# A change to a kernel

A Trainium2 kernel in raw Bass. Each change is traced through the code before it is run; then its result is given, and at the end why.

## The inputs

From the reference program:

~~~python
D_MODEL = 1024
BATCH = 1
SEQ = 1024
DEPTH = 1
CHUNK = 64
Q_BLOCK = 128
MEM_LEN = 256
NORM_EPS = 1e-6
MIX_WIDTH = D_MODEL
MLA_WIDTH = MIX_WIDTH // 2
RWKV_WIDTH = MIX_WIDTH - MLA_WIDTH
MLA_HEADS = 8
MLA_V_DIM = MLA_WIDTH // MLA_HEADS
MLA_NOPE_DIM = MLA_V_DIM
MLA_ROPE_DIM = MLA_NOPE_DIM // 2
MLA_Q_RANK = 3 * D_MODEL // 16
MLA_KV_RANK = D_MODEL // 8
ROPE_THETA = 10000.0
RWKV_HEAD = 64
RWKV_HEADS = RWKV_WIDTH // RWKV_HEAD
DECAY_RANK = 32
ICL_RANK = 32
GATE_RANK = 96
VRES_RANK = 32
GN_EPS = 64e-5
CA_HEADS = 4
CA_HEAD_DIM = D_MODEL // CA_HEADS
D_FF = 4 * D_MODEL
MLA_COLS = MLA_Q_RANK + MLA_KV_RANK + MLA_ROPE_DIM
RWKV_COLS0 = 3 * RWKV_WIDTH + DECAY_RANK + ICL_RANK + GATE_RANK
RWKV_COLS = RWKV_COLS0 + VRES_RANK
IN_COLS0 = MLA_COLS + RWKV_COLS0
IN_COLS = MLA_COLS + RWKV_COLS
kernel_name = "hybrid_mla_rwkv7_stream_encoder"
~~~

The reference program's inputs, by name, type and shape:

~~~text
x: float32 [1, 1024, 1024]
mem: float32 [1, 256, 1024]
positions: int32 [1, 1024]
mix_norm: float32 [1, 1024]
w_in_first: float32 [1024, 2048]
w_in_rest: float32 [0, 1024, 2080]
shift_mu_first: float32 [1696]
shift_mu_rest: float32 [0, 1728]
mla_q_norm: float32 [1, 192]
mla_w_uq: float32 [1, 192, 768]
mla_kv_norm: float32 [1, 128]
mla_w_ukv: float32 [1, 128, 1024]
mla_out_norm: float32 [1, 512]
rwkv_w0: float32 [1, 512]
rwkv_w2: float32 [1, 32, 512]
rwkv_a0: float32 [1, 512]
rwkv_a2: float32 [1, 32, 512]
rwkv_g2: float32 [1, 96, 512]
rwkv_v0: float32 [0, 512]
rwkv_v2: float32 [0, 32, 512]
rwkv_k_k: float32 [1, 512]
rwkv_k_a: float32 [1, 512]
rwkv_r_k: float32 [1, 8, 64]
rwkv_ln_w: float32 [1, 512]
rwkv_ln_b: float32 [1, 512]
w_out: float32 [1, 1024, 1024]
ca_norm: float32 [1, 1024]
mem_norm: float32 [1024]
ca_wq: float32 [1, 1024, 1024]
ca_wkv: float32 [1, 1024, 2048]
ca_wo: float32 [1, 1024, 1024]
mlp_norm: float32 [1, 1024]
mlp_w_up: float32 [1, 1024, 4096]
mlp_w_down: float32 [1, 4096, 1024]
final_norm: float32 [1024]
~~~

## The kernel

This version passes the check below. Parts that the changes do not touch are left out, as marked.

~~~python
from contextlib import ExitStack
import math
import numpy as np
import concourse.bass as bass
from concourse import mybir
F32 = mybir.dt.float32
F32R = mybir.dt.float32r
I32 = mybir.dt.int32
ACT = mybir.ActivationFunctionType
ALU = mybir.AluOpType
AX_X = mybir.AxisListType.X
P = 128
D = 1024
S = 1024
# ... lines 15 to 18 left out
CH = 64
NC = S // CH
HD = 64
# ... lines 22 to 25 left out
PAD = BLK * (CH + 1)
MLA_HEADS = 8
PAIRS = 4
# ... lines 29 to 37 left out
T_CQ, T_CQWA, T_CKV, T_GK, T_R, T_K, T_V = 0, 1, 2, 3, 4, 8, 12
# ... lines 39 to 42 left out
C_ID, C_MS, C_ML, C_BQ, C_SEL, C_E1, C_E2, C_BO, C_BM, C_RA, C_RB = (
# ... lines 44 to 46 left out
NCON = 1942
SPARE = 1280
# ... lines 49 to 62 left out
def constants():
# ... lines 64 to 66 left out
    same = part // CH == free // CH
    row, col = i[:, None] % CH, np.arange(CH)[None, :]
    c[:, C_ID:C_ID + P] = np.eye(P)
    for n in range(3):
        c[:, C_MS + CH * n:C_MS + CH * n + CH] = (row < col) if n == 1 else (row <= col)
    c[:, C_ML:C_ML + CH] = col < row
    for n in range(LEVELS):
        m = BLK << n
        c[:, C_BQ + CH * n:C_BQ + CH * n + CH] = (
            (row // (2 * m) == col // (2 * m)) & (row % (2 * m) < m) & (col % (2 * m) >= m))
    for h in range(2):
        c[:, C_SEL + CH * h:C_SEL + CH * h + CH] = part == col + HD * h
    c[:, C_CV:C_CV + P] = np.eye(P) - same / HD
    r = np.arange(ROPE)
    half = ROPE // 2
# ... lines 82 to 93 left out
    c[0, C_RA:C_RA + P] = i < CH
    c[0, C_RB:C_RB + P] = np.where(i >= CH, -1e30, 0.0)
# ... lines 96 to 105 left out
    plan, left, u, half, owed = {}, 24, FILL, 1, 0
# ... lines 107 to 121 left out
        self.sem, self.names, self.n = semaphore, names, len(names)
# ... lines 123 to 125 left out
    def at(self, name, turn=0):
        return (turn + 1) * self.n + self.pos[name]
    def one(self, name):
        assert self.names[self.next % self.n] == name, (self.names[self.next % self.n], name)
        self.next += 1
        return 1
def build(nc, x_t, mem_t, pos, wall, vecs, con_d, headw, wv_d, lora_d, out_t):
    with ExitStack() as ctx:
# ... lines 134 to 151 left out
        con, con_r = overlay(("con", [P, NCON + SPARE], F32), ("con_r", [P, NCON + SPARE], F32R))
# ... lines 153 to 164 left out
        ident = con[:, C_ID:C_ID + P]
        PS = ctx.enter_context(nc.psum_tensor("PS", [P, 8, HALF], F32))
        def two(b):
            return PS[:, b:b + 2, :].rearrange("p a n -> p (a n)")
        def win(w):
            return slice(P * w, P * w + P)
# ... lines 171 to 186 left out
        cq_upper = con[HD:P, NCON + 512:NCON + 1024]
# ... lines 188 to 191 left out
        rAR = [sa[:, 2048 * n:2048 * n + 2048].rearrange("p (w a t) -> p w a t", w=NW, a=2) for n in range(2)]
        rB, rBh, rKh = ([place(b + n) for n in range(2)] for b in (4, 6, 8))
# ... lines 194 to 198 left out
        rAL = [hs_[:, t:t + S].rearrange("p (w h n) -> p w h n", w=NW, h=2) for t in (0, 3072)]
# ... lines 200 to 207 left out
        lora_g = [con[:, NCON + P * n:NCON + P * n + P] for n in range(2)]
# ... lines 209 to 213 left out
        def chunks_in_dram(k, c):
            return matrices[k].rearrange("(c m b) n -> c m (b n)", c=2, b=CH // BLK)[c, :, 0:CH * CH].rearrange(
                "m (p n) -> p m n", n=CH)
        def blocks_in_dram(k):
            return matrices[k][:, 0:BLK * CH].rearrange("p (i n) -> p i n", n=CH)[:, :, 0:BLK]
        def chunk(c):
            return slice(CH * c, CH * c + CH)
# ... lines 221 to 225 left out
        mem_rs = con[:, NCON + 256:NCON + 512]
# ... lines 227 to 246 left out
        a_stored, a_blocks_loaded, x_blocks_stored = sem("a_stored"), sem("a_blocks_loaded"), sem("x_blocks_stored")
# ... lines 248 to 288 left out
        first_half, second_half = slice(0, HALF), slice(HALF, S)
        spare = [con[:, C_MS + HALF * k:C_MS + HALF * k + HALF] for k in range(6)]
# ... lines 291 to 384 left out
        for h in range(MLA_HEADS):
            p, last = h // 2 - 1, h == MLA_HEADS - 1
            for q in range(NW):
# ... lines 388 to 390 left out
                if p >= 0 and h % 2:
                    m_pe += [f"sp{p}_0", f"sp{p}_1"] * (q == 0)
                    m_dve += [f"ot{p}_0", f"ot{p}_1"] * (q == 1)
# ... lines 394 to 403 left out
        m_dve += [f"s2{p}", f"vr{p}", f"ot{p}_0", f"ot{p}_1"]
        m_pe += [f"sm{p}", f"sp{p}_0", f"sp{p}_1"]
        def o_banks(p):
            return (3, 1, 3) if p < PAIRS - 1 else (6, 6, 6)
        M_PE, M_ACT, M_DVE, M_POOL = (Steps(sem("mla_pe"), m_pe), Steps(sem("mla_act"), m_act),
# ... lines 409 to 412 left out
        P_PE = Steps(sem("prep_pe"), each(["lw0", "lw1", "la0", "la1", "ks0", "ks1", "al0", "al1", "al2", "al3",
                                           "rk0", "rk1"]))
        P_ACT = Steps(sem("prep_act"), each(["tw0", "tw1", "ta0", "ta1", "kksq", "kl0", "kl1", "W", "kf", "Wi", "wt0", "wt1", "afirst"]))
        P_DVE = Steps(sem("prep_dve"), each(
# ... lines 417 to 419 left out
        O_PE = Steps(sem("post_pe"), each(["vs0", "vs1", "lg0", "lg1"]))
# ... lines 421 to 439 left out
                    c = 4 * g + k
                    if c < NC - 1:
                        l_dve += [f"st{p}_{c}"]
                    l_pe += ([f"y{p}_{c}", f"st{p}_{c}"] if k == 0 else
                             [f"st{p}_{c}", f"y{p}_{c}"] if c < NC - 1 else [f"y{p}_{c}"])
                    if more:
                        doubling = [f"{'qz'[k % 2]}{k // 2}_{v}" for v in nx]
                        l_pe += doubling + [f"sc{nx[k]}" if k < 2 else f"tok{nx[k - 2]}"]
                        l_dve += doubling
                    if more and k < 2:
                        l_dve += [f"sc{nx[k]}"]
                    if k == 3:
                        l_act += [f"y{p}_{g}"]
                    if more and k >= 2:
                        l_act += [f"{x}{nx[k - 2]}" for x in ("ag", "bk", "vz")]
                if more:
                    l_pe += [f"akv{v}" for v in nx]
                    l_act += [f"akv{v}" for v in nx]
        L_PE, L_ACT, L_DVE, L_POOL = (Steps(sem("loop_pe"), l_pe), Steps(sem("loop_act"), l_act),
                                      Steps(sem("loop_dve"), l_dve), Steps(sem("loop_pool"), l_pool))
        def following(p, g, k):
            return (p, 2 * g + 2 + k) if g < NW // 2 - 1 else (p + 1, k)
        def places(g, k):
            return range(11 * g + 7 + 2 * k, 11 * g + 9 + 2 * k)
        def place_of(p, s):
            return (p, s) if s < SLOTS else (p + 1, s - SLOTS)
        def beside_heads(h, q):
            i = 9 * (h - BESIDE) + q
            if h < BESIDE:
# ... lines 469 to 475 stand in the diff
                                             + ([f"o{g // 2 - 1}_{g % 2}"] if g >= 2 else [])
                                             + ([f"t{g}"] if g < CA_STEPS else [])])
        C_ACT = Steps(sem("ca_act"), [x for g in range(CA_STEPS) for x in
                                      [f"e{g}"] + ([f"h{g // 2 - 2}"] if g % 2 == 0 and g >= 4 else [])]
                      + [f"h{CA_STEPS // 2 - 2}", f"h{CA_STEPS // 2 - 1}"])
        C_DVE = Steps(sem("ca_dve"), ["m0", "b0"] + [x for g in range(CA_STEPS) for x in
                                                     ([f"c{g - 1}"] if g else []) + [f"r{g}", f"p{g}"]
                                                     + ([f"m{g + 1}", f"b{g + 1}"] if g < CA_STEPS - 1 else [])
]
                      + [f"c{CA_STEPS - 1}"])
        STEPS = (MP_ACT, MP_DVE, MP_PE, M_PE, M_ACT, M_DVE, M_POOL, P_PE, P_ACT, P_DVE, P_POOL, O_PE, O_ACT, O_DVE,
                 L_PE, L_ACT, L_DVE, L_POOL, C_PE, C_ACT, C_DVE, W_SUM, X_SUM, EV)
        block = ctx.enter_context(nc.Block())
        @block.sync
        def _(sp):
            def weights(u0, n):
                with sp.Fori(0, n // 2) as i:
                    for k in range(2):
                        sp.wait_ge(w_split, 2 * i + (u0 + k + 1))
                        sp.dma_start(wraw[:, k, :], wall[bass.ds(2 * i + (u0 + k), 1)].rearrange(
                            "a p n -> (a p) n")).then_inc(raw_loaded[k], 16)
            sp.dma_start(vec[:, :], vecs).then_inc(vec_loaded, 16)
            for kt in range(KT):
                if kt in FIRST_WEIGHTS:
                    u = FIRST_WEIGHTS.index(kt)
                    sp.dma_start(wraw[:, u, :], wall[U_IN + u]).then_inc(raw_loaded[u], 16)
                sp.dma_start(H[:, kt, :], x_t[kt]).then_inc(x_loaded[kt], 16)
            sp.dma_start(con[:, 0:NCON], con_d).then_inc(con_loaded, 16)
            weights(U_IN + 2, 2)
# ... lines 505 to 513 left out
                sp.dma_start(wv_sb, wv_d[:, P * p:P * p + P]).then_inc(wv_loaded, 16)
            def weight(u):
                sp.wait_ge(w_split, u + 1)
                sp.dma_start(wraw[:, u % 2, :], wall[u]).then_inc(raw_loaded[u % 2], 16)
            def store_o(p):
                sp.wait_ge(M_DVE.sem, M_DVE.at(f"ot{p}_1", -1))
                sp.dma_start(o_dram[p], o_stage[:, :]).then_inc(o_stored, 16)
            sp.wait_ge(xn_ready, KT)
            sp.wait_ge(sq_ready, KT)
            sp.dma_start(posi, pos.broadcast_to([P, S])).then_inc(pos_loaded, 16)
            head_weights(0)
            for u in range(4, 11):
                weight(u)
            head_weights(1)
            for u in range(11, 15):
                weight(u)
            head_weights(2)
            store_o(0)
            weight(15)
            store_o(1)
            head_weights(3)
            def lora_first(n):
                if n >= 1:
                    sp.wait_ge(P_PE.sem, P_PE.at(f"la1_{n - 1}", -1))
                else:
                    sp.wait_ge(acc_ready, U_OUT + 2)
                sp.dma_start(lora_wa, lora_d[n, :, 0:2 * P]).then_inc(lora_loaded, 16)
            def lora_gate(m):
                if m >= 2:
                    sp.wait_ge(O_PE.sem, O_PE.at(f"lg1_{m - 2}", -1))
# ... lines 544 to 550 stand in the diff
                                     ).then_inc(a_stored, 16)
                sp.wait_ge(a_stored, 64 * (n + 1))
                sp.dma_start(bA, blocks_in_dram(0)).then_inc(a_blocks_loaded, 16)
            def inverse(n):
                if n + 1 < PAIRS:
                    lora_first(n + 1)
                sp.wait_ge(P_DVE.sem, P_DVE.at(f"xt_{n}", -1))
                sp.dma_start(blocks_in_dram(1), bX).then_inc(x_blocks_stored, 16)
                sp.dma_start(blocks_in_dram(2), bXT).then_inc(x_blocks_stored, 16)
                sp.wait_ge(x_blocks_stored, 32 * (n + 1))
                if n >= 2:
                    sp.wait_ge(L_PE.sem, L_PE.at(f"pg{n - 2}_{NW - 1}", -1))
                if n == 0:
                    sp.wait_ge(M_PE.sem, M_PE.at(f"s{MLA_HEADS - 1}_{NW - 1}", -1))
                for half in range(2):
                    for k in range(2):
                        for c in range(2):
                            sp.dma_start(rXX[n % 2][chunk(c), k, 4 * half:4 * half + 4].rearrange("p w h n -> p (w h) n"),
                                         chunks_in_dram(1 + k, c)[:, 8 * half:8 * half + 8]).then_inc(xx_loaded[half], 16)
            lora_first(0)
            lora_gate(0)
            store_o(2)
            blocks(0)
            inverse(0)
            sp.wait_ge(o_stored, 16 * (PAIRS - 1))
            for p in range(PAIRS):
                if p < PAIRS - 1:
                    blocks(p + 1)
                    inverse(p + 1)
# ... lines 580 to 657 left out
        def _(pool):
# ... lines 659 to 674 left out
            def pair_norm(p):
                pool.wait_ge(M_DVE.sem, M_DVE.at(f"o{2 * p + 1}_3", -1))
# ... lines 677 to 679 left out
                pool.wait_ge(M_DVE.sem, M_DVE.at(f"vr{p}", -1))
                nc.gpsimd.tensor_tensor(mFac, mSq, con[:, C_NH:C_NH + 16], ALU.pow).then_inc(
                    M_POOL.sem, M_POOL.one(f"pw{p}"))
            def prep(n, s):
                i = n % 2
                wt = rW.rearrange("p (c t) -> p c t", c=NC)[:, :, CH - 1:CH].broadcast_to([P, NC, CH])
                if s == 17:
# ... lines 687 to 689 left out
                    nc.gpsimd.tensor_tensor(rAR[i][:, :, 1, :], proj[:, T_R + n, :].rearrange("p (w t) -> p w t", w=NW),
                                            rW.rearrange("p (w t) -> p w t", w=NW),
                                            ALU.mult).then_inc(P_POOL.sem, P_POOL.one(f"rt_{n}"))
                if s == 22:
                    pool.wait_ge(P_DVE.sem, P_DVE.at(f"rk_{n}", -1))
# ... lines 695 to 697 left out
                if s == 22:
                    nc.gpsimd.tensor_tensor(rBh[i].rearrange("p (c t) -> p c t", c=NC),
                                            rB[i].rearrange("p (c t) -> p c t", c=NC), wt,
# ... lines 701 to 713 left out
            for p in range(PAIRS):
# ... lines 715 to 717 left out
                if p == PAIRS - 2:
# ... lines 719 to 721 left out
                    nc.gpsimd.memset(step[:, 0:S:CH], 0.0).then_inc(step_made, 1)
                    for s in range(SLOTS):
                        prep(0, s)
            for p in range(PAIRS):
                for g in range(NW // 2):
                    for k in range(2):
# ... lines 728 to 735 left out
                        nc.gpsimd.tensor_tensor(
                            rDg[0:HD, 256 * i:256 * i + 256].rearrange("p (c h n) -> p c h n", c=2, h=2),
                            ident[0:HD, 0:HD].rearrange("p (a b n) -> p a b n", a=1, b=1).broadcast_to([HD, 2, 2, HD]),
                            rWT[p % 2][:, 2 * w:2 * w + 2].rearrange("p c (h n) -> p c h n", n=1).broadcast_to(
# ... lines 740 to 776 left out
        def _(pe):
# ... lines 778 to 796 left out
            def norm_sum(n, bank=4):
# ... lines 798 to 801 left out
                for w in range(NW):
                    last = nc.tensor.matmul(PS[:, bank, w:w + 1], ssum[:, win(w)], con[:, C_ONE:C_ONE + 1],
                                            start=True, stop=True)
                last.then_inc(nsum_ready, 1)
            def norm_spread(n, bank=4):
                pe.wait_ge(rstd_ready, n)
                for w in range(NW):
                    last = nc.tensor.matmul(PS[:, bank + w // 4, P * (w % 4):P * (w % 4) + P],
                                            small[:, 16 + w:17 + w].broadcast_to([P, P]), ident,
# ... lines 811 to 818 left out
            def keep_busy(bank, n, source=con):
# ... lines 820 to 825 left out
            for half in range(2):
                nc.tensor.matmul(PS[:, 4 + half, :], step[:, 1:2].broadcast_to([P, P]),
# ... lines 828 to 857 left out
            ones = con[:, C_ONE:C_ONE + 1].broadcast_to([P, P])
            for half in range(2):
                hs = slice(HALF * half, HALF * half + HALF)
                last = nc.tensor.matmul(PS[:, half, :], ones, mP[0][:, hs], start=True, stop=True)
            last.then_inc(MP_PE.sem, MP_PE.one("skv"))
            for half in range(2):
                hs = slice(HALF * half, HALF * half + HALF)
                nc.tensor.matmul(PS[:, 4 + half, :], ones, mQ[:, hs], start=True, stop=False)
                last = nc.tensor.matmul(PS[:, 4 + half, :], con[0:HD, C_ONE:C_ONE + 1].broadcast_to([HD, P]),
# ... lines 867 to 871 left out
            for half in range(2):
                hs = slice(HALF * half, HALF * half + HALF)
                nc.tensor.matmul(PS[:, half, :], con[96:P, C_E1:C_E1 + P], proj[96:P, T_GK, hs], start=True, stop=True)
                last = nc.tensor.matmul(PS[:, 2 + half, :], con[96:P, C_E2:C_E2 + P], proj[96:P, T_GK, hs],
# ... lines 876 to 880 left out
            def halves(k):
                return slice(HALF * k, HALF * k + HALF)
            def m_at(st, name):
                pe.wait_ge(st.sem, st.at(name, -1))
# ... lines 885 to 908 left out
            def value_proj(p):
# ... lines 910 to 912 left out
                for w in range(NW):
                    last = nc.tensor.matmul(PS[:, 4 + w // 4, P * (w % 4):P * (w % 4) + P], proj[:, T_CKV, win(w)], wv_sb,
                                            start=True, stop=True)
                last.then_inc(M_PE.sem, M_PE.one(f"vp{p}"))
            def mla_scores(h, q):
                if q == 0:
                    m_at(M_DVE, f"q{h}")
# ... lines 920 to 922 left out
                if q in (4, 5) and h % 2 and h >= 3:
                    m_at(M_DVE, f"ot{h // 2 - 1}_{q - 4}")
                if q == 5 and h % 2 == 0 and h >= 2:
                    m_at(M_DVE, f"vr{h // 2 - 1}")
                b = 2 * (q % 2)
                for part in range(q // 4 + 1):
                    n = min(HALF, P * (q + 1) - HALF * part)
                    nc.tensor.matmul(PS[:, b + part, 0:n], mQ[:, win(q)], mK[:, HALF * part:HALF * part + n],
# ... lines 931 to 933 left out
            def mla_turn(h, q):
# ... lines 935 to 943 left out
                for k in range(q + 1):
                    last = nc.tensor.transpose(PS[:, 4 + k // 4, P * (k % 4):P * (k % 4) + P], mP[q % 2][:, win(k)], ident)
                last.then_inc(M_PE.sem, M_PE.one(f"t{h}_{q}"))
            def mla_values(h, q):
                m_at(M_ACT, f"t{h}_{q}")
                j, hd = q // 2, h % 2
                if j >= 1:
                    m_at(M_DVE, f"o{h}_{j - 1}")
                elif h >= 1:
                    m_at(M_DVE, f"o{h - 1}_3")
                else:
                    pe.wait_ge(half_free, FILL - 4)
                own, other = (slice(HD * n, HD * n + HD) for n in (hd, 1 - hd))
                at = slice(P * (q % 2), P * (q % 2) + P)
                if q == 0:
                    for rows, cols in ((slice(0, HD), own), (slice(HD, P), other)):
                        last = nc.tensor.matmul(PS[cols, 6, at], mV[rows, 0, HD * hd:HD * hd + HD], mPT[0][rows, 0:P],
                                                start=True, stop=True)
                else:
                    for k in range(q + 1):
                        last = nc.tensor.matmul(PS[own if k % 2 == 0 else other, 6, at], mV[:, k, HD * hd:HD * hd + HD],
                                                mPT[q % 2][:, win(k)], start=(k < 2), stop=(k >= q - 1))
                last.then_inc(M_PE.sem, M_PE.one(f"o{h}_{q}"))
            def pair_squares(p):
                m_at(M_POOL, f"sq{p}")
                for w in range(NW):
                    last = nc.tensor.matmul(PS[:, o_banks(p)[0], 2 * w:2 * w + 2], o_stage[:, win(w)],
                                            con[:, C_BO:C_BO + P:HD], start=True, stop=True)
                last.then_inc(M_PE.sem, M_PE.one(f"sm{p}"))
            def pair_factors(p, half):
                m_at(M_POOL, f"pw{p}")
                if p == PAIRS - 1 and half == 1:
                    m_at(M_DVE, f"ot{p}_0")
                for q in range(4 * half, 4 * half + 4):
                    for hd in range(2):
                        last = nc.tensor.matmul(PS[HD * hd:HD * hd + HD, o_banks(p)[1 + half], P * (q % 4):P * (q % 4) + P],
                                                mFac[:, 2 * q + hd:2 * q + hd + 1].broadcast_to([P, HD]), ident,
# ... lines 981 to 986 left out
            def r_at(st, name):
                pe.wait_ge(st.sem, st.at(name, -1))
            def low_rank(weights, rows, t, bank, half):
                return nc.tensor.matmul(PS[:, bank, :], weights, proj[rows, t, halves(half)], start=True, stop=True)
            def block_sums(half, mask, src, bank):
                return nc.tensor.matmul(PS[:, bank, :], con[:, mask:mask + P], src[:, halves(half)], start=True, stop=True)
            def prep(n, s):
                i, wa, sem_ = n % 2, slice(64, P), P_PE.sem
                def one(name):
                    return P_PE.one(f"{name}_{n}")
                if s == 0:
                    pe.wait_ge(lora_loaded, 16 * (n + 1))
                    if n == 0:
                        pe.wait_ge(acc_free, U_OUT + 2)
                        pe.wait_ge(rp_act, 2)
                    else:
                        r_at(P_DVE, f"bv1_{n - 1}")
                    low_rank(lora_wa[wa, 0:P], wa, T_CQWA, 7, 0).then_inc(sem_, one("lw0"))
                if s == 1:
                    r_at(P_ACT, f"tw0_{n}")
                    low_rank(lora_wa[wa, 0:P], wa, T_CQWA, 7, 1).then_inc(sem_, one("lw1"))
                if s == 2:
                    r_at(P_ACT, f"tw1_{n}")
                    low_rank(lora_wa[wa, P:2 * P], wa, T_CQWA, 7, 0).then_inc(sem_, one("la0"))
                if s == 3:
                    r_at(P_ACT, f"ta0_{n}")
                    low_rank(lora_wa[wa, P:2 * P], wa, T_CQWA, 7, 1).then_inc(sem_, one("la1"))
                if s == 6:
                    r_at(P_ACT, f"kksq_{n}")
                    block_sums(0, C_BO, rBh[i], 7).then_inc(sem_, one("ks0"))
# ... lines 1017 to 1037 stand in the diff
                if s == BONUS + 1:
                    r_at(P_DVE, f"bv0_{n}")
                    block_sums(1, C_BO, proj[:, T_R + n, :], 7).then_inc(sem_, one("rk1"))
            def post(m, s):
                y, sem_ = proj[:, T_R + m, :], O_PE.sem
                def one(name):
                    return O_PE.one(f"{name}_{m}")
                if s == 6:
                    if m >= 1:
                        r_at(O_DVE, f"out1_{m - 1}")
                    r_at(O_ACT, f"ysq_{m}")
                    block_sums(0, C_BM, rSq, 6).then_inc(sem_, one("vs0"))
                if s == 7:
                    r_at(O_ACT, f"vl0_{m}")
                    block_sums(1, C_BM, rSq, 6).then_inc(sem_, one("vs1"))
                if s == 16:
                    r_at(O_ACT, f"vl1_{m}")
                    pe.wait_ge(gate_loaded, 16 * (m + 1))
                    low_rank(lora_g[m % 2][0:96], slice(0, 96), T_GK, 6, 0).then_inc(sem_, one("lg0"))
                if s == 17:
                    if m < PAIRS - 1:
                        r_at(O_DVE, f"out0_{m}")
                    low_rank(lora_g[m % 2][0:96], slice(0, 96), T_GK, 6 if m < PAIRS - 1 else 0, 1).then_inc(sem_, one("lg1"))
            def scores(p, w):
                i = p % 2
                if w == 0:
                    r_at(P_POOL, f"rt_{p}")
                    r_at(P_DVE, f"kt_{p}")
                    r_at(P_ACT, f"afirst_{p}")
                if w % 2:
# ... lines 1068 to 1072 left out
                for h, c in ((0, 0), (1, 1), (0, 1), (1, 0)):
                    rows = slice(HD * h, HD * h + HD)
                    nc.tensor.matmul(PS[chunk(c), h, 0:CH], rB[i][rows, win(w)][:, chunk(c)], rAR[i][rows, w, 1, chunk(c)],
                                     start=True, stop=True)
                    last = nc.tensor.matmul(PS[chunk(c), h, CH:3 * CH].rearrange("p (a n) -> p a n", a=2),
                                            proj[rows, T_K + p, win(w)][:, chunk(c)], rAR[i][rows, w, :, chunk(c)],
                                            start=True, stop=True)
                last.then_inc(L_PE.sem, L_PE.one(f"sc{p}_{w}"))
            def tokens(p, w):
# ... lines 1082 to 1085 left out
                nc.tensor.transpose(PS[:, b, 0:P], rAR[i][:, w, 0, :], ident)
                nc.tensor.transpose(PS[:, b, P:2 * P], rBh[i][:, win(w)], ident)
                nc.tensor.transpose(PS[:, b, 2 * P:3 * P], rKh[i][:, win(w)], ident)
                nc.tensor.matmul(PS[:, b, 3 * P:4 * P], proj[:, T_V + p, win(w)], con[:, C_CV:C_CV + P],
                                 start=True, stop=True).then_inc(
                    L_PE.sem, L_PE.one(f"tok{p}_{w}"))
            def a_v(p, w):
                s = w % 2
                r_at(L_ACT, f"vz{p}_{w}")
                for h in range(2):
                    for c in range(2):
                        last = nc.tensor.matmul(PS[chunk(c), s, HD * h:HD * h + HD], rSC[s][chunk(c), h, 1, :],
                                                rVZ[s][chunk(c), h, HD:P], start=True, stop=True)
                last.then_inc(L_PE.sem, L_PE.one(f"akv{p}_{w}"))
            def double_q(lv, p, w):
# ... lines 1101 to 1105 left out
                for h in range(2):
                    for c in range(2):
                        last = nc.tensor.matmul(PS[chunk(c), 2 + 2 * s, CH * h:CH * h + CH], rAL[p % 2][chunk(c), w, h, :],
                                                rXX[p % 2][chunk(c), 1, w, h, :], start=True, stop=True)
                last.then_inc(L_PE.sem, L_PE.one(f"q{lv}_{p}_{w}"))
            def double_z(lv, p, w):
                s = w % 2
                r_at(L_DVE, f"q{lv}_{p}_{w}")
                if lv < LEVELS - 1:
                    for h in range(2):
                        for c in range(2):
                            nc.tensor.matmul(PS[chunk(c), 2 + 2 * s, P + CH * h:P + CH * h + CH], rQ[s][chunk(c), h, :],
                                             rXX[p % 2][chunk(c), 0, w, h, :], start=True, stop=True)
                for h in range(2):
                    for c in range(2):
                        last = nc.tensor.matmul(PS[chunk(c), 2 + 2 * s, 2 * P + CH * h:2 * P + CH * h + CH],
                                                rXX[p % 2][chunk(c), 0, w, h, :], rQ[s][chunk(c), h, :], start=True, stop=True)
                last.then_inc(L_PE.sem, L_PE.one(f"z{lv}_{p}_{w}"))
            def solve(p, w):
# ... lines 1125 to 1127 left out
                for h in range(2):
                    for c in range(2):
                        last = nc.tensor.matmul(PS[chunk(c), 2 + 2 * s, win(h)], rXX[p % 2][chunk(c), 1, w, h, :],
                                                rAG[s][chunk(c), h, :], start=True, stop=True)
                last.then_inc(L_PE.sem, L_PE.one(f"pg{p}_{w}"))
            def local(p, w):
# ... lines 1134 to 1139 left out
                def to_r(h, c):
                    return PS[0:HD, 2 + 2 * s + c, CH * h:CH * h + CH]
                def to_y(h, c):
                    return PS[HD:P, 2 + 2 * s + c, CH * h:CH * h + CH]
                def from_b(h, c, to, cols):
                    nc.tensor.matmul(to, rPG[s][chunk(c), h, cols], rSC[s][chunk(c), h, 0, :], start=(h == 0), stop=False)
                def from_k(h, c):
                    return nc.tensor.matmul(to_y(h, c), rVZ[s][chunk(c), h, HD:P], rSC[s][chunk(c), h, 2, :],
                                            start=False, stop=(h == 1))
                for h in range(2):
                    from_b(h, 0, to_r(h, 0), slice(0, HD))
                    from_b(h, 1, to_y(h, 1), slice(HD, P))
                    from_b(h, 1, to_r(h, 1), slice(0, HD))
                    from_b(h, 0, to_y(h, 0), slice(HD, P))
# ... lines 1154 to 1157 left out
            def from_r(p, w, h, c):
                rows = slice(HD * h, HD * h + HD)
                return nc.tensor.matmul(PS[0:HD, 2 + 2 * (w % 2) + c, CH * h:CH * h + CH],
                                        con[rows, C_SEL + CH * h:C_SEL + CH * h + CH],
                                        rAR[p % 2][rows, w, 1, chunk(c)], start=False, stop=(h != c))
# ... lines 1163 to 1167 left out
            def carry(p, w):
                s = w % 2
                for h in range(2):
                    hc = slice(HD * h, HD * h + HD)
                    to = slice(P * s + HD * h, P * s + HD * h + HD)
                    def take(c, cols, left, k, start, stop):
                        return nc.tensor.matmul(PS[cols, c, to], left[chunk(c), h, cols], rBK[s][chunk(c), k, hc],
                                                start=start, stop=stop)
                    low, high = slice(0, HD), slice(HD, P)
# ... lines 1177 to 1194 left out
            def outputs(p, c):
# ... lines 1196 to 1200 left out
                cc = slice(CH * (c % 4), CH * (c % 4) + CH)
# ... lines 1202 to 1217 left out
            def memory_sums():
                r_at(P_DVE, f"bv1_{PAIRS - 1}")
                for kt in range(KT):
                    pe.wait_ge(mm_act, kt // 4 + 1)
                    last = nc.tensor.matmul(PS[:, 7, 0:MEM], con[:, C_ONE:C_ONE + 1].broadcast_to([P, P]),
# ... lines 1223 to 1225 left out
            def memory_values(u):
# ... lines 1227 to 1235 left out
                for t in range(2):
                    for a, w in ((0, high), (0, low), (1, high)):
                        for half in range(2):
                            last = nc.tensor.matmul(PS[:, V_BANKS[t][half], :], memn(u, a)[:, win(t)], w[:, halves(half)],
                                                    start=(u == 0 and a == 0 and w is high), stop=(u == KT - 1 and a == 1))
                last.then_inc(mv_done, 1)
            def memory_keys(u):
# ... lines 1243 to 1249 left out
                for kt in range(KT):
                    for w, b in ((high, 0), (high, 1), (low, 0)):
                        last = nc.tensor.matmul(PS[:, 6 + u % 2, 0:MEM], w[:, win(kt)], memn(kt, b),
# ... lines 1253 to 1360 left out
            def cscores(g):
# ... lines 1362 to 1369 left out
                for w in range(2):
                    for k in range(2):
                        last = nc.tensor.matmul(PS[:, 4 + g % 2, MEM * w:MEM * w + MEM], cQ[:, 2 * a + k, win(2 * j + w)],
                                                cK[:, 2 * a + k, :], start=(k == 0), stop=(k == 1))
                last.then_inc(C_PE.sem, C_PE.one(f"s{g}"))
            def cturn(g):
# ... lines 1376 to 1378 left out
                for k in range(2):
                    for w in range(2):
                        last = nc.tensor.transpose(PS[:, 6 + g % 2, win(2 * k + w)], cP[g % 2][:, w, win(k)], ident)
# ... lines 1382 to 1419 left out
            def product(g):
# ... lines 1421 to 1424 left out
                for k in range(ROWS):
# ... lines 1426 to 1429 left out
                    for a, b in ((0, 0), (0, 1), (1, 0)):
                        last = nc.tensor.matmul(PS[:, bank_of(g), :], w[:, a, win(k)], x[:, b, :],
                                                start=(k == 0 and (a, b) == (0, 0)), stop=(k == ROWS - 1 and a == 1))
                last.then_inc(part_done, 1)
            def final_sum(half):
# ... lines 1435 to 1439 left out
                for w in range(4 * half, 4 * half + 4):
                    last = nc.tensor.matmul(PS[:, PS_BANKS, w:w + 1], fsum[:, win(w)], con[:, C_ONE:C_ONE + 1], start=True, stop=True)
                last.then_inc(f_pe, 1)
            def final_spread(half):
# ... lines 1444 to 1447 left out
                for w in range(4):
                    last = nc.tensor.matmul(PS[:, bank_of(slot(GEMMS - 1, P5, 2)) if half else PS_BANKS + 1, win(w)],
                                            small[:, 16 + 4 * half + w:17 + 4 * half + w].broadcast_to([P, P]), ident,
# ... lines 1451 to 1479 left out
        def _(act):
# ... lines 1481 to 1506 left out
            nc.scalar.activation(mCos, mT[1], ACT.Sin, bias=con[:, C_PI2:C_PI2 + 1], scale=-1.0).then_inc(
# ... lines 1508 to 1514 left out
            def latent_factor(bank, name, rows, dst):
                act.wait_ge(MP_PE.sem, MP_PE.at(f"s{name}", -1))
                nc.scalar.activation(dst, two(bank), ACT.Ln, bias=con[:, C_EPS:C_EPS + 1], scale=1.0 / rows).then_inc(
# ... lines 1518 to 1529 left out
            def m_at(st, name):
                act.wait_ge(st.sem, st.at(name, -1))
# ... lines 1532 to 1538 left out
            def mla_exp(h, q):
                n, hd = P * (q + 1), h % 2
                m_at(M_DVE, f"m{h}_{q}")
# ... lines 1542 to 1556 left out
            def keep_other(h, j):
                hd, n = h % 2, 2 * P
                own, other = (slice(HD * k, HD * k + HD) for k in (hd, 1 - hd))
                m_at(M_PE, f"o{h}_{2 * j + 1}")
                if j == 0 and hd == 0 and h >= 4:
                    m_at(M_DVE, f"ot{h // 2 - 2}_1")
# ... lines 1563 to 1565 left out
            def halves(k):
                return slice(HALF * k, HALF * k + HALF)
            def r_at(st, name):
                act.wait_ge(st.sem, st.at(name, -1))
            def prep(n, s):
                i, sem_ = n % 2, P_ACT.sem
                def one(name):
                    return P_ACT.one(f"{name}_{n}")
                if s in (0, 1):
                    if s == 0 and n >= 1:
                        r_at(P_DVE, f"rk_{n - 1}")
                    r_at(P_PE, f"lw{s}_{n}")
                    nc.scalar.activation(rT1[:, halves(s)], PS[:, 7, :], ACT.Tanh, bias=vech[:, n:n + 1],
                                         scale=0.5).then_inc(sem_, one(f"tw{s}"))
                if s in (2, 3):
                    r_at(P_PE, f"la{s - 2}_{n}")
                    nc.scalar.activation(rA[:, halves(s - 2)], PS[:, 7, :], ACT.Tanh, bias=vech[:, 4 + n:5 + n],
                                         scale=0.5).then_inc(sem_, one(f"ta{s - 2}"))
                if s == 5:
                    r_at(P_DVE, f"kk_{n}")
                    if n >= 2:
                        r_at(L_PE, f"tok{n - 2}_{NW - 1}")
                    nc.scalar.activation(rBh[i], rKK, ACT.Square).then_inc(sem_, one("kksq"))
                if s in (6, 7):
                    r_at(P_PE, f"ks{s - 6}_{n}")
                    if s == 6 and n >= 2:
                        r_at(L_PE, f"tok{n - 2}_{NW - 1}")
                    nc.scalar.activation(rB[i][:, halves(s - 6)], PS[:, 7, :], ACT.Ln).then_inc(sem_, one(f"kl{s - 6}"))
                if s == 10:
                    r_at(P_DVE, f"L_{n}")
                    if n >= 1:
                        r_at(P_POOL, f"bh_{n - 1}")
                        r_at(P_DVE, f"at_{n - 1}")
                    nc.scalar.activation(rW, rWi, ACT.Exp, scale=-half_e).then_inc(sem_, one("W"))
                    r_at(P_ACT, f"kl1_{n}")
                    nc.scalar.activation(rB[i], rB[i], ACT.Exp, scale=-0.5).then_inc(sem_, one("kf"))
                if s == 11:
                    r_at(P_ACT, f"W_{n}")
                    nc.scalar.activation(rWi, rWi, ACT.Exp, scale=half_e).then_inc(sem_, one("Wi"))
                if s == 12:
                    if n >= 2:
                        r_at(L_POOL, f"dg{n - 2}_{NW - 1}")
                    wt = rW.rearrange("p (c t) -> p c t", c=NC)[:, :, CH - 1]
                    nc.scalar.copy(rWT[i][:, :, 0], wt[0:HD]).then_inc(sem_, one("wt0"))
                    nc.scalar.copy(rWT[i][:, :, 1], wt[HD:P]).then_inc(sem_, one("wt1"))
                if s == 17:
                    r_at(P_DVE, f"nkk_{n}")
                    if n >= 2:
                        r_at(L_PE, f"tok{n - 2}_{NW - 1}")
                    nc.scalar.copy(rAR[i][:, :, 0, :].rearrange("p w (c t) -> p w c t", c=2)[:, :, :, 0],
                                   rKK.rearrange("p (w c t) -> p w c t", w=NW, c=2)[:, :, :, 0]).then_inc(
                        sem_, one("afirst"))
            def post(m, s):
# ... lines 1619 to 1623 left out
                if s in (6, 7):
                    r_at(O_PE, f"vs{s - 6}_{m}")
                    nc.scalar.activation(rSq[:, halves(s - 6)], PS[:, 6, :], ACT.Ln, bias=con[:, C_GE:C_GE + 1]).then_inc(
# ... lines 1627 to 1653 left out
            def mixed_high(i):
                kt, at = MIXED[i]
                if kt == 0:
                    act.wait_ge(o_loaded, 16 * (PAIRS - 1))
                    r_at(P_DVE, f"al3_{PAIRS - 1}")
                    r_at(P_POOL, f"bh_{PAIRS - 1}")
                if kt == 3:
                    r_at(M_DVE, f"ot{PAIRS - 1}_1")
# ... lines 1662 to 1671 left out
            def memory_step(s):
# ... lines 1673 to 1677 left out
                if s == 10:
                    act.wait_ge(mm_pe, 1)
                    nc.scalar.activation(mem_rs, PS[:, 7, 0:MEM], ACT.Ln, bias=con[:, C_EPS:C_EPS + 1],
# ... lines 1681 to 1713 left out
            for h in range(MLA_HEADS):
                if h % 2 == 0 and h >= 4:
                    m_at(M_DVE, f"vr{h // 2 - 2}")
# ... lines 1717 to 1785 left out
            def cheads(o):
                act.wait_ge(C_PE.sem, C_PE.at(f"o{o}_1", -1))
# ... lines 1788 to 1952 left out
        def _(dve):
# ... lines 1954 to 1983 left out
            nc.vector.tensor_copy(mask_row[:, 0:P], con[0:1, C_RA:C_RA + P]).then_inc(mask_made, 1)
            nc.vector.tensor_copy(mask_row[:, P:2 * P], con[0:1, C_RB:C_RB + P]).then_inc(mask_made, 1)
# ... lines 1986 to 2024 left out
            mp(nc.vector.tensor_scalar(mT[0], mT[0], con[:, C_INV:C_INV + 1], None, ALU.mult), "ang")
# ... lines 2026 to 2044 left out
            mp(nc.vector.tensor_scalar(mCS[96:P], mSin[96:P], con[96:P, C_SGN:C_SGN + 1], MLA_SCALE, ALU.mult, ALU.mult),
# ... lines 2046 to 2068 left out
            def m(ins, name):
                ins.then_inc(M_DVE.sem, M_DVE.one(name))
            def m_at(st, name):
                dve.wait_ge(st.sem, st.at(name, -1))
# ... lines 2073 to 2081 left out
            def keep_o(h, j):
                hd, n = h % 2, 2 * P
                own = slice(HD * hd, HD * hd + HD)
# ... lines 2085 to 2088 left out
            def pair_sums(p):
                m_at(M_ACT, f"e{2 * p + 1}_{NW - 1}")
                m(nc.vector.scalar_tensor_tensor(mFac, mSum[p % 2], EPS, mSum[p % 2], ALU.mult, ALU.mult), f"s2{p}")
                m_at(M_DVE, f"s2{p}")
# ... lines 2093 to 2095 left out
            def o_out(p, half):
                m_at(M_PE, f"sp{p}_{half}")
                cols = slice(HALF * half, HALF * half + HALF)
                m(nc.vector.scalar_tensor_tensor(o_stage[:, cols], mO[p % 2][:, cols], vec[:, V_ON + p:V_ON + p + 1],
                                                 PS[:, o_banks(p)[1 + half], :], ALU.mult, ALU.mult), f"ot{p}_{half}")
# ... lines 2101 to 2104 left out
            def r_at(st, name):
                dve.wait_ge(st.sem, st.at(name, -1))
            def halves(k):
                return slice(HALF * k, HALF * k + HALF)
            def prep(n, s):
                i = n % 2
                kk_, r_, v_ = proj[:, T_K + n, :], proj[:, T_R + n, :], proj[:, T_V + n, :]
                def r(ins, name):
                    ins.then_inc(P_DVE.sem, P_DVE.one(f"{name}_{n}"))
                def own(name):
                    r_at(P_DVE, f"{name}_{n}")
# ... lines 2116 to 2124 left out
                    if n == 0:
                        dve.wait_ge(step_made, 3)
                    r(nc.vector.tensor_tensor_scan(rWi, rStep, rT1, 0.0, ALU.mult, ALU.add), "L")
                if s == 4:
                    r_at(P_ACT, f"ta1_{n}")
                    r(nc.vector.tensor_scalar(rA, rA, -0.5, -0.5, ALU.mult, ALU.add), "na")
                if s == 4:
                    own("na")
                    r(nc.vector.tensor_scalar(rT1, rA, 1.0, vec[:, V_KA + n:V_KA + n + 1], ALU.add, ALU.mult), "am")
                if s == 5:
                    own("am")
                    r(nc.vector.scalar_tensor_tensor(rT1, rT1, 1.0, kk_, ALU.subtract, ALU.mult, reverse0=True), "k2")
                if s == 14:
                    r_at(P_ACT, f"kf_{n}")
                    r(nc.vector.scalar_tensor_tensor(rKK, rB[i], 1e12, rKK, ALU.min, ALU.mult), "nkk")
                if s == 15:
                    own("nkk")
                    if n >= 2:
                        r_at(L_PE, f"tok{n - 2}_{NW - 1}")
                    r(nc.vector.tensor_tensor(
                        rAR[i][:, :, 0, :].rearrange("p w (c t) -> p w c t", c=2)[:, :, :, 1:CH],
                        rKK.rearrange("p (w c t) -> p w c t", w=NW, c=2)[:, :, :, 1:CH],
                        rW.rearrange("p (w c t) -> p w c t", w=NW, c=2)[:, :, :, 0:CH - 1], ALU.mult), "at")
                if s == 16:
                    r(nc.vector.tensor_tensor(rA, rA, rKK, ALU.mult), "b")
                if s == 16:
                    own("b")
                    r_at(P_ACT, f"Wi_{n}")
                    r(nc.vector.tensor_tensor(rB[i], rA, rWi, ALU.mult), "bt")
# ... lines 2154 to 2170 stand in the diff
                if s == 24:
                    if n >= 1:
                        dve.wait_ge(x_blocks_stored, 32 * n)
                    r(nc.vector.memset(bX, 0.0), "x0")
                    own("x0")
                    r(nc.vector.memset(sc_s[:, 3456:3712:BLK + 1], 1.0), "x1")
                if s in SUBST:
                    for j in SUBST[s]:
                        if j == 0:
                            own("x1")
                            dve.wait_ge(a_blocks_loaded, 16 * (n + 1))
                        else:
                            own(f"xa{j - 1}")
                        shape = [P, BLK - 1 - j, j + 1]
                        below, part = bX[:, j + 1:BLK, 0:j + 1], bT[:, j + 1:BLK, 0:j + 1]
                        r(nc.vector.tensor_tensor(part, bA[:, j + 1:BLK, j:j + 1].broadcast_to(shape),
                                                  bX[:, j:j + 1, 0:j + 1].broadcast_to(shape), ALU.mult), f"xm{j}")
                        own(f"xm{j}")
                        r(nc.vector.tensor_tensor(below, below, part, ALU.add), f"xa{j}")
                if s == max(SUBST):
                    own(f"xa{BLK - 2}")
                    r(nc.vector.tensor_copy(bXT, bX.rearrange("p i n -> p n i")), "xt")
                if s in (BONUS, BONUS + 1):
                    k = s - BONUS
                    r_at(P_PE, f"rk{k}_{n}")
                    if k == 0 and n == 0:
                        m_at(M_PE, f"qp{MLA_HEADS - 1}")
                    r(nc.vector.tensor_tensor(rBV[n][:, halves(k)], PS[:, 7, :], v_[:, halves(k)], ALU.mult), f"bv{k}")
            def post(m, s):
                y = proj[:, T_R + m, :]
                def r(ins, name):
                    ins.then_inc(O_DVE.sem, O_DVE.one(f"{name}_{m}"))
# ... lines 2203 to 2218 left out
            def masked_scores(p, w):
                s = w % 2
                r_at(L_PE, f"sc{p}_{w}")
                nc.vector.tensor_tensor(rSC[s].rearrange("p h k n -> p h (k n)"), PS[:, 0:2, 0:3 * CH],
                                        con[:, C_MS:C_MS + 3 * CH].rearrange("p (a n) -> p a n", a=1).broadcast_to(
                                            [P, 2, 3 * CH]), ALU.mult).then_inc(L_DVE.sem, L_DVE.one(f"sc{p}_{w}"))
# ... lines 2225 to 2312 left out
            nc.vector.tensor_copy(rST[HD:P], ident[HD:P, HD:P].rearrange("p (a b n) -> p a b n", a=1, b=1)
                                  .broadcast_to([HD, NC, 2, HD])).then_inc(rp_dve, 1)
# ... lines 2315 to 2318 left out
            def masked_q(lv, p, w):
                s = w % 2
                r_at(L_PE, f"q{lv}_{p}_{w}")
                mask = con[:, C_BQ + CH * lv:C_BQ + CH * lv + CH].rearrange("p (a n) -> p a n", a=1)
                nc.vector.tensor_tensor(rQ[s], PS[:, 2 + 2 * s, 0:P].rearrange("p (h n) -> p h n", h=2),
                                        mask.broadcast_to([P, 2, CH]), ALU.mult).then_inc(
# ... lines 2325 to 2395 left out
            def crow_max(g):
                cols = slice(2 * (g % 8), 2 * (g % 8) + 2)
# ... lines 2398 to 2402 left out
            def normalise(g):
                cols = slice(2 * (g % 8), 2 * (g % 8) + 2)
# ... lines 2405 to 2407 left out
                c(nc.vector.tensor_tensor(cP[g % 2], cP[g % 2], cInv[:, cols].rearrange(
                    "p (w n) -> p w n", n=1).broadcast_to([P, 2, MEM]), ALU.mult), f"p{g}")
# ... lines 2410 to 2573 left out
            def final_var(half):
                cols = slice(4 * half, 4 * half + 4)
# ... lines 2576 to 2664 left out
def tiles(w, rows):
# ... lines 2666 to 2676 left out
    at = mla + 3 * rw
# ... lines 2678 to 2732 left out
~~~

## The check

Each version is built for the chip and then run in the instruction-level simulator with its race detector on. The run must end, and the outputs must be finite and agree with the reference within bounds. A version can fail by a data race, a semaphore race, a deadlock, NaN or inf, wrong values, a read of memory that it has not written, or a refusal by the build. The simulator fills memory that was never written with NaN and refuses most reads of bytes that still belong to an earlier tile. The race detector takes semaphore waits and drains, with what follows from them, as order. Queue order serves between TensorE's matmuls and transposes, except in the row-tile case below; on another engine it does not order a compute instruction's write after an earlier compute instruction's read, whatever the distance. It also counts as data races, when nothing orders them, two engines on one PSUM bank and 32-partition quadrant, reads included; two matmuls from different row tiles of one tiling mode into one bank and quadrant; and two Pool instructions in which different Q7 cores both read or both write the same 16 partitions, the cores being counted from each operand's start partition. A wait on an engine's compute instruction covers its earlier compute instructions. Most reads of SBUF or PSUM bytes last written under another tensor's name are refused, padding included.

## Change 1, to the kernel above

~~~diff
--- before.py
+++ after.py
@@ -469,7 +469,7 @@
                 return ()
             if i < 9:
                 return ((0,), (1,), (2,), (3, 4), (5, 6), (7, 8, 9), (10, 11), (12, 13, 14), (15, 16, 17))[i]
-            return ((), (18, 19), (20, 21, 22), (24,), (), (26, 27), (28, 29, 30), (33, 34), ())[i - 9]
+            return ((), (18,), (19, 21, 22), (24,), (26, 27), (28, 29, 30), (33,), (34,), ())[i - 9]
         mm_act, mm_dve, mm_pe = sem("mem_act"), sem("mem_dve"), sem("mem_pe")
         C_PE = Steps(sem("ca_pe"), ["s0"] + [x for g in range(CA_STEPS + 2) for x in
                                              ([f"s{g + 1}"] if g < CA_STEPS - 1 else [])
@@ -544,7 +544,7 @@
                 sp.dma_start(lora_g[m % 2], lora_d[m, :, 2 * P:3 * P]).then_inc(gate_loaded, 16)
             def blocks(n):
                 for half in range(2):
-                    sp.wait_ge(P_DVE.sem, P_DVE.at(f"al{2 * half + 1}_{n}", -1))
+                    sp.wait_ge(P_DVE.sem, P_DVE.at(f"al{2 + half}_{n}", -1))
                     for c in range(2):
                         sp.dma_start(chunks_in_dram(0, c)[:, 8 * half:8 * half + 8],
                                      rAL[n % 2][chunk(c), 4 * half:4 * half + 4].rearrange("p w h n -> p (w h) n")
@@ -1017,21 +1017,22 @@
                 if s == 7:
                     r_at(P_ACT, f"kl0_{n}")
                     block_sums(1, C_BO, rBh[i], 7).then_inc(sem_, one("ks1"))
-                if 18 <= s < 22:
-                    k = s - 18
-                    if k == 0:
+                if s in (18, 19):
+                    if s == 18:
                         r_at(P_ACT, f"kl1_{n}")
                         r_at(P_DVE, f"bt_{n}")
                         r_at(P_ACT, f"afirst_{n}")
                     else:
-                        r_at(P_DVE, f"al{k - 1}_{n}")
-                    rows = slice(HD * (k % 2), HD * (k % 2) + HD)
-                    for j in range(4):
-                        w = 4 * (k // 2) + j
-                        for c in range(2):
-                            last = nc.tensor.matmul(PS[chunk(c), 7, CH * j:CH * j + CH], rAR[i][rows, w, 0, chunk(c)],
-                                                    rB[i][rows, win(w)][:, chunk(c)], start=True, stop=True)
-                    last.then_inc(sem_, one(f"al{k}"))
+                        r_at(P_DVE, f"al1_{n}")
+                    head = s - 18
+                    rows = slice(HD * head, HD * head + HD)
+                    for half in range(2):
+                        for j in range(4):
+                            w, at = 4 * half + j, 4 * CH * half + CH * j
+                            for c in range(2):
+                                last = nc.tensor.matmul(PS[chunk(c), 7, at:at + CH], rAR[i][rows, w, 0, chunk(c)],
+                                                        rB[i][rows, win(w)][:, chunk(c)], start=True, stop=True)
+                        last.then_inc(sem_, one(f"al{2 * head + half}"))
                 if s == BONUS:
                     r_at(P_DVE, f"rk_{n}")
                     block_sums(0, C_BO, proj[:, T_R + n, :], 7).then_inc(sem_, one("rk0"))
@@ -2154,17 +2155,20 @@
                 if s == 17:
                     own("k2")
                     r(nc.vector.tensor_tensor(kk_, rT1, rWi, ALU.mult), "kt")
-                if 18 <= s < 22:
-                    k = s - 18
-                    r_at(P_PE, f"al{k}_{n}")
-                    if k == 0 and n == 0:
-                        m_at(M_DVE, f"ot{PAIRS - 2}_1")
-                    if n >= 2:
-                        dve.wait_ge(a_stored, 64 * (n - 1))
-                    r(nc.vector.tensor_tensor(
-                        rAL[i][:, 4 * (k // 2):4 * (k // 2) + 4, k % 2, :], PS[:, 7, 0:256].rearrange("p (a n) -> p a n", a=4),
-                        con[:, C_ML:C_ML + CH].rearrange("p (a n) -> p a n", a=1).broadcast_to([P, 4, CH]), ALU.mult),
-                        f"al{k}")
+                if s in (18, 19):
+                    for half in range(2):
+                        head = s - 18
+                        k = 2 * head + half
+                        r_at(P_PE, f"al{2 * head + 1}_{n}")
+                        if k == 0 and n == 0:
+                            m_at(M_DVE, f"ot{PAIRS - 2}_1")
+                        if n >= 2:
+                            dve.wait_ge(a_stored, 64 * (n - 1))
+                        r(nc.vector.tensor_tensor(
+                            rAL[i][:, 4 * half:4 * half + 4, head, :],
+                            PS[:, 7, 256 * half:256 * half + 256].rearrange("p (a n) -> p a n", a=4),
+                            con[:, C_ML:C_ML + CH].rearrange("p (a n) -> p a n", a=1).broadcast_to([P, 4, CH]), ALU.mult),
+                            f"al{k}")
                 if s == 21:
                     r_at(P_POOL, f"rt_{n}")
                     r(nc.vector.scalar_tensor_tensor(r_, r_, vec[:, V_RK + n:V_RK + n + 1], rT1, ALU.mult, ALU.mult), "rk")
~~~

### Trace

1. The diff, hunk by hunk.
 - `beside_heads`: the tuples for `i - 9` become `(), (18,), (19, 21, 22), (24,), (26, 27), (28, 29, 30), (33,), (34,), ()`. Slot 20 is gone, and slots 26 to 33 come one place earlier.
 - SP `blocks(n)`: the wait moves from `al1`/`al3` to `al2`/`al3` on `P_DVE`. It guards the DMAs that read `rAL`.
 - PE `prep`: four slots 18–21 become two. Each slot does one head and both halves, in PSUM bank 7, columns 0–511.
 - DVE `prep`: the four `al` products now run in slots 18 and 19, two per slot, with `al{2*head+1}` as the wait.

2. Step order. `Steps.one` asserts the order of names, and `P_PE` lists `al0, al1, al2, al3`. PE emits `al{2 * head + half}`: slot 18 gives al0 and al1, slot 19 gives al2 and al3. DVE emits `k = 2*head + half` in the same order. The `P_DVE` list is left out. The printed DVE body has nothing between `kt` (slot 17) and `rk` (slot 21) except the `al` steps, both before and after, so the sequence al0..al3 is unchanged.

3. Is anything lost with slot 20? For pair 0, PE used it for al2 and DVE for al2, and both are now in slot 19. All `P_ACT` names are emitted at slots up to 17. Pool runs `for s in range(SLOTS)` for pair 0, so it does not use this table. The remaining numbers 18, 19, 21, 22, 24, 26–30, 33 and 34 each still appear once and in rising order.

4. PE addresses. With head 0, half 0, j 0, `at` is 0. With half 0, j 3, it is 192. With half 1, j 0, it is 256, and with half 1, j 3 it is 448, ending at 512. That is 512 fp32, exactly one 2 KiB bank. `w = 4*half + j` covers 0..7, within NW = 8. Operands are rows 0–63 or 64–127, and outputs are partitions `chunk(c)`. Each matmul has `start=True, stop=True`. As the Trainium skill's PSUM page states, `first_mm` clears bits and not data, so the later half does not destroy the earlier one.

5. Row tiles. Within slot 18 every matmul uses rows 0–63, and c selects different quadrants. Slot 19 uses rows 64–127 into the same bank and quadrants. Can they be unordered? PE first does `r_at(P_DVE, f"al1_{n}")`, and DVE al1 has waited for `P_PE` al1. Head 0's matmuls are therefore complete before head 1's start.

6. Bank 7 between PE and DVE. Old al0 could be read as soon as PE al0 finished. Now PE goes on into half 1 of the same bank with no wait, so a DVE read that waited only for al0 would collide. The new line is `r_at(P_PE, f"al{2 * head + 1}_{n}")`, executed for both halves: al1 for k = 0 and 1, al3 for k = 2 and 3. The PE stream into the bank is finished before either read. In the other direction, slot 19 waits for DVE al1, which covers al0. After al3, the next bank 7 writer is `rk0` in slot BONUS, behind `r_at(P_DVE, f"rk_{n}")`, and `rk` comes after DVE al3. Before al0, ACT's read of ks1 ends with kl1, which slot 18 waits for. MLA (banks 0–6), `post` (6, 0) and the loop (0–5) stay off bank 7 in the printed lines.

7. DVE addresses. For k = 1, destination `rAL[i][:, 4:8, 0, :]`, source columns 256–511 viewed as `[P, 4, 64]`. For k = 2, destination `rAL[i][:, 0:4, 1, :]`, columns 0–255. PE wrote w = 4..7 in columns 256–511 for each head, so the mapping agrees. One PSUM input and one SBUF mask are legal on this engine.

8. The store of `rAL`. Half 0 reads w 0..3 of both heads: al0 and al2. The new wait is al2, which covers al0. Half 1 reads al1 and al3, and waits for al3. While half 0's DMA reads, DVE may still write al3, but that is w 4..7, disjoint bytes. The old al1 wait would now have been too early, and the hunk changes it consistently.

9. Reuse of `rAL`. For n = 2, `a_stored >= 64` means pair 0's four DMAs of 16 each. For n = 3 it is 128. SP issues pair n-1's stores only after pair n-2's full count, since `blocks` ends by waiting 64*(n+1), so the count cannot be met by mixed pairs. `double_q` of pair n-2 read the same buffer on PE before these al matmuls, and the DVE wait on `P_PE` covers earlier PE work. For n = 0 the `ot2_1` wait remains at k = 0.

10. Waits removed. PE al1 no longer waits for DVE al0, and al3 no longer for al2. The first served only to free columns 0–255, and these are no longer reused by half 1. PE's other inputs, `rAR` and `rB`, stay behind `bt` and `afirst`. Later consumers use al3 or `rk`: `mixed_high` waits for al3, and Pool's `bh` for `rk`. Both still follow all four products.

11. Deadlock through slots. At the place of 18, PE waits only for earlier slots, and DVE waits for PE in the same slot. At 19, PE waits for DVE slot 18. Slots 26/27 now sit one place earlier. DVE there waits for `a_blocks_loaded >= 16`. SP reaches that after `store_o(2)` (`ot2_1`) and al3, both behind DVE, so no circle forms. Slot 33: PE waits for `rk`, DVE waits for rk0 and `qp7`. Slot 34: PE waits for bv0, now a place earlier. The calls that place these slots among the MLA steps are left out; the printed waits point backwards.

12. Does the earlier timing expose overlaid memory? `rBV[0]` is guarded by the semaphore wait on `qp7`, not by position. The substitution's first product waits for `x1` and `a_blocks_loaded`. `rXX` for pair 0 still waits for the last M_PE score. The overlay offsets of `bT`, `bXT` and `rBV` are left out, so only these waits can be weighed.

13. Weighing. No printed access loses its order. The riskiest new access is DVE reading half 0 of bank 7 after PE has been sent on into half 1. It is closed by the wait on `al{2 * head + 1}`. Next is the half 0 store, closed by `al{2 + half}`. What remains open is hidden overlays touched by the earlier slots 26–33. The forecast is a pass.

Verdict before the run: it passes the check (chance of passing: 84 in 100).

### Result

The version passed the check. It also gave the right result on a Trainium2 chip.

## Why change 1 passed

A near version failed with a data race:

~~~text
PsumBankConflict: PSUM bank conflict (core 0): PE WRITE(PS) and the earlier PE WRITE(PS) both use PSUM bank 7, partitions 0-31, and nothing orders them: the earlier instruction is PE instruction #1611 and engine PE is only synchronized with PE instructions through #1585. PSUM collision: two Tensor Engine matmuls from different row tiles (stationary operands at SBUF partitions 0 and 64, tiling mode 64x64) write the same PSUM bank quadrant (partitions 0-63 and 0-63) without ordering. The PE array runs different row tiles of one tiling mode concurrently; on trn2 this is NRT error 1004 (PSUM_COLLISION) at 4 or more fp32 columns per matmul and silently wrong sums at 1-2 columns.
[cut]
~~~

From that version to this one (the hunks that bear on the fault; 2 others are left out):

~~~diff
--- before.py
+++ after.py
@@ -1023,15 +1023,15 @@
                         r_at(P_DVE, f"bt_{n}")
                         r_at(P_ACT, f"afirst_{n}")
-                    for head in range(2):
-                        k = 2 * (s - 18) + head
-                        if k >= 2:
-                            r_at(P_DVE, f"al{k - 2}_{n}")
-                        rows = slice(HD * head, HD * head + HD)
+                    else:
+                        r_at(P_DVE, f"al1_{n}")
+                    head = s - 18
+                    rows = slice(HD * head, HD * head + HD)
+                    for half in range(2):
                         for j in range(4):
-                            w, at = 4 * (k // 2) + j, 4 * CH * head + CH * j
+                            w, at = 4 * half + j, 4 * CH * half + CH * j
                             for c in range(2):
                                 last = nc.tensor.matmul(PS[chunk(c), 7, at:at + CH], rAR[i][rows, w, 0, chunk(c)],
                                                         rB[i][rows, win(w)][:, chunk(c)], start=True, stop=True)
-                        last.then_inc(sem_, one(f"al{k}"))
+                        last.then_inc(sem_, one(f"al{2 * head + half}"))
                 if s == BONUS:
                     r_at(P_DVE, f"rk_{n}")
@@ -2157,6 +2157,8 @@
                     r(nc.vector.tensor_tensor(kk_, rT1, rWi, ALU.mult), "kt")
                 if s in (18, 19):
-                    for k in (2 * (s - 18), 2 * (s - 18) + 1):
-                        r_at(P_PE, f"al{k}_{n}")
+                    for half in range(2):
+                        head = s - 18
+                        k = 2 * head + half
+                        r_at(P_PE, f"al{2 * head + 1}_{n}")
                         if k == 0 and n == 0:
                             m_at(M_DVE, f"ot{PAIRS - 2}_1")
~~~

The easiest break is between the two heads on the Tensor Engine. Head 0 takes its operands from partitions 0–63, head 1 from 64–127, so they are different row tiles, and both write all quadrants of PSUM bank 7. The message gives the rule, and the Trainium skill's PSUM page agrees: different row tiles of one tiling mode may not write one bank and quadrant unordered.

Here a slot holds one head, so its sixteen matmuls share a row tile. Head 1 begins only after `r_at(P_DVE, f"al1_{n}")`; the DVE's al1 itself waited for `P_PE` al1, so head 0's writes are complete.

The near version looped `for head in range(2)` inside a slot and waited only `if k >= 2`. At slot 18, k = 0 and k = 1 followed each other with no wait: stationary partitions 0 and then 64, mode 64x64, bank 7, as the message says. Likely these are its pair. Separate columns (0–255 and 256–511) did not help.

That version's DVE also waited for `al{k}` alone, so it could read bank 7 while the other head was still being written. Now both reads wait for `al{2 * head + 1}`. No run shows that second conflict by itself. Regrouping by head makes half 0 complete at al2, which the store's wait follows.

The trace in hindsight. The forecast was right. Step 5 decided it: it asked about row tiles and closed the question by the al1 wait; step 6 closed the DVE read of bank 7. One step is false: step 10 says that PE al1's old wait for DVE al0 "served only to free columns 0–255". In the old order al0 was head 0 and al1 was head 1 of the same half, so that wait also kept the two row tiles apart in bank 7, and PE's al1 writes off DVE's al0 read of it. Dropping it is safe only because al0 and al1 now belong to one head and both DVE reads wait for PE al1. Steps 2, 9, 11 and 12 leaned on left-out lines: the `P_DVE` name list, `double_q`'s calls, the placing calls and the overlay offsets. The passing run settles for the simulator that no deadlock or race arises from slots 26 to 33 coming earlier, and the name order of step 2; the chip run gave right values.

To carry over. When small matmuls are regrouped to fill one PSUM bank, check which SBUF partitions each stationary operand starts at: disjoint columns do not separate different row tiles of one tiling mode that write the same quadrant, so a completion wait or an explicit drain must stand between them, and a reader of those quadrants must wait for the last of these writes into the bank that is not itself held behind that read.
